# A change to a kernel

A Trainium2 kernel in raw Bass. Each change is traced through the code before it is run; then its result is given, and at the end why.

## The inputs

From the reference program:

~~~python
D_MODEL = 1024
BATCH = 1
SEQ = 128
DEPTH = 2
DEC_BATCH = 1
DEC_SEQ = 256
PAST_LEN = 128
GRID_W = 64
C_CONV = 256
CONV_W = 31
C_FNO = 256
FNO_GROUPS = 4
FNO_GW = C_FNO // FNO_GROUPS
N_HEADS = 8
HEAD_DIM = 64
C_RWKV = N_HEADS * HEAD_DIM
G_RANK = 128
W_RANK = 64
A_RANK = 64
N_DIR = 2
N_BRANCH = 3
D_FF = 2816
N_EXPERTS = 8
TOP_K = 2
D_FF_E = 1408
N_DENSE = (DEPTH + 1) // 2
N_MOE = DEPTH // 2
RMS_EPS = 1e-6
LN_EPS = 1e-5
GN_EPS = 64e-5
OFF_CONV = 0
OFF_FNO = OFF_CONV + 2 * C_CONV
OFF_RWKV = OFF_FNO + C_FNO
N_SHIFT = 3 * C_RWKV + G_RANK + N_DIR * (W_RANK + A_RANK)
OFF_GATE = OFF_RWKV + N_SHIFT
D_IN = OFF_GATE + N_BRANCH * D_MODEL
kernel_name = "hybrid_conv_fnet_rwkv7_diffusion_step"
~~~

## The kernel

This version passes the check below. Parts that the changes do not touch are left out, as marked.

~~~python
from contextlib import ExitStack
import numpy as np
import concourse.bass as bass
from concourse import mybir
P = 128
DM, DEPTH = 1024, 2
TP, TS = 128, 256
T = TP + TS
SEG = ((0, TP), (TP, T))
KD = DM // P
GRID, CONV_W = 64, 31
CC, CF, CR = 256, 256, 512
HD, NH = 64, 8
# ... lines 14 to 22 left out
DFF, KF = 2816, 22
BRANCHES = (1, 0, 2)
NE, DE, KE = 8, 1408, 11
CHUNKS = ((0, 512), (512, 512), (1024, 384))
# ... lines 27 to 33 stand in the diff
NPC = len(E_PIECES)
E_RAW, E_PARTS = NPC // 2, 4
E_AHEAD = E_PARTS - 1
assert NPC % E_RAW == 0 and NPC % E_PARTS == 0
CHUNK_PIECES = KD
NCODE = 3 * NE
E_RAW_AT = 25640
NJOB = 16
DECAY = float(np.exp(-0.5))
# ... lines 43 to 45 left out
I32 = mybir.dt.int32
# ... lines 47 to 49 left out
AX = mybir.AxisListType
def tables():
# ... lines 52 to 57 left out
    out["code"] = np.tile(np.arange(24), (P, 1))
# ... lines 59 to 66 left out
    for name, n in (("p", TP), ("s", TS)):
        t = np.arange(n)
        ang = 2 * np.pi * (np.outer(t, t) % n) / n
        scale = 1.0 / np.sqrt(n * HD)
        both = np.stack([np.cos(ang), -np.sin(ang)]) * scale
        out["time_" + name] = both.reshape(2, n // P, P, n).transpose(2, 1, 0, 3).reshape(P, -1)
    s, t = np.arange(C)[:, None], np.arange(C)[None, :]
    both = []
# ... lines 75 to 87 left out
FIRST = ("ident", "ones", "before", "iota", "code", "token", "eps")
def table_columns():
    at, n = {}, 0
    for k, v in tables().items():
        at[k] = (n, v.shape[1])
        n += v.shape[1]
    return at, n
VEC = {
    "A": (("dw_w", 62), ("dw_b", 2), ("conv_ln_g", 2), ("conv_ln_b", 2), ("norm1", 8), ("norm2", 8)),
    "B": (("b_ada", 48), ("shift_mu", 15), ("dec_w0", 8), ("iclr_a0", 8), ("k_k", 4), ("k_a", 4),
# ... lines 98 to 104 stand in the diff
    return 0 if c in (2, 5) else 1 if c % 3 == 0 else 2
def starts(d):
    return (0, 2) if d == 0 else (1, 5)
def nxt(d, c):
# ... lines 109 to 118 left out
def e_transposes(pe, s, transpose, psum, eprod, i, c):
# ... lines 120 to 122 left out
    k0, kn = DOWN[c]
    for k in range(kn):
        last = transpose(psum[6 + c % 2][:, k * P:(k + 1) * P], eprod[:, (k0 + k) * P:(k0 + k + 1) * P])
    last.then_inc(s("e_pT_full"), 1)
def e_turned(psum, parts_, c):
    k0, kn = DOWN[c]
    src = psum[6 + c % 2][:, 0:kn * P].rearrange("p (k s) -> p k s", k=kn)
    return (src,) + tuple(p[:, k0:k0 + kn, :] for p in parts_)
def e_landed(n):
    return f"e_first{n}" if n < E_AHEAD else f"e_in{n % E_RAW}"
def e_rest(eng, s, e_raw, e_w, i, n):
    _, _, kn, _, w = E_PIECES[n % NPC]
    eng.wait_ge(s("e_rounded"), i * NPC + n + 1)
    wr, wl = (p[:, 0:kn * w] for p in e_w[n % E_PARTS])
    eng.tensor_tensor(wl, e_raw[n % E_RAW][:, 0:kn * w], wr.bitcast(F32), ALU.subtract).then_inc(s("e_rest"), 1)
def build(nc, dram, outs, marks):
    yp, ys, new_state = outs
    tcol, ncols = table_columns()
    with ExitStack() as ctx:
# ... lines 142 to 144 left out
        psum = [ctx.enter_context(nc.psum_tensor(f"bank{i}", [P, 512], F32)) for i in range(8)]
        used = {}
        def cut(name, start, n):
            used[name] = (start, start + n)
            assert start + n <= TOTAL, (name, start + n)
            return nc.alloc_sbuf_tensor_at(name, [P, n], F32, offset=base + 4 * start, align_bytes=4)[:, :]
        def parts(name, w, k, *starts):
            return [nc.alloc_sbuf_tensor_at(f"{name}_{part}", [P, k * w], F32R, offset=base + 4 * start, align_bytes=4)[:, :]
                    .rearrange("p (k t) -> p k t", k=k) for part, start in zip(("rounded", "rest"), starts)]
# ... lines 154 to 167 left out
        low_end = o
# ... lines 169 to 239 left out
        w_parts = [parts(f"weights{i}", P, 4, at_("St") + 1024 * i, at_("St") + 1024 * i + 512) for i in range(NSLOT)]
        branch_parts = [parts("fnp", T, 2, at_("low"), used["cq"][1]), parts("cvp", T, 2, at_("hT"), at_("hT") + 2 * T),
                        parts("yp", T, NM, at_("hT") + 4 * T, at_("Y"))]
        ring_r = [parts(f"ring{i}", 2 * SLOT // 4, 2, at_(f"ring{i}"))[0].rearrange("p a b -> p (a b)") for i in range(RING)]
        wide = [parts(f"wide{i}", P, 4, at_("hT") + 512 * i)[0] for i in range(3)]
        o = low_end
        htok = cut("htok", o, 3 * DM).rearrange("p (j d) -> p j d", j=3)
        hT_parts = parts("htoken", DM, 3, o, o + 3 * DM)
        h_sums = cut("h_sums", o, 3 * DM).rearrange("p (j d) -> p j d", j=3)
        hgt = cut("hgt", o + 3 * DM, DM); o += 6 * DM
# ... lines 250 to 259 stand in the diff
        esig = cut("esig", o, 512); o += 512
# ... lines 261 to 266 stand in the diff
        assert o <= E_RAW_AT
        o = E_RAW_AT
        e_raw = [cut(f"e_raw{i}", o + i * DM, DM) for i in range(E_RAW)]; o += E_RAW * DM
        e_w = [[p[:, 0, :] for p in parts(f"e_w{i}", DM, 1, o + 2 * i * DM, o + (2 * i + 1) * DM)] for i in range(E_PARTS)]
        assert o + 2 * E_PARTS * DM <= ROUTER
        BELOW_NORM = min(n for n in range(E_RAW) if used[f"e_raw{n}"][1] > used["sq"][0])
        assert used["e_raw0"][0] >= used["z"][0] + 2 * KD * T
        def tab(name):
            a, n = tcol[name]
            return first[:, a:a + n] if name in FIRST else second[:, a - n_first:a - n_first + n]
        ident, ones, heads, before, iota = (tab(k) for k in ("ident", "ones", "heads", "before", "iota"))
        pair_mask = tab("pair_mask").rearrange("p (d w) -> p d w", d=2)
        level_mask = tab("level_mask").rearrange("p (l w) -> p l w", l=2 * LEVELS)
        time_p = tab("time_p").rearrange("p (j k n) -> p j k n", j=1, k=2)
        time_s = tab("time_s").rearrange("p (j k n) -> p j k n", j=2, k=2)
        eps = {v: tab("eps")[:, i:i + 1] for i, v in enumerate((1e-6, 1e-5, 64e-5))}
# ... lines 283 to 288 left out
                    r += n
        def v(name, l, i=0, n=1):
            g, r = vat[name, l]
# ... lines 292 to 297 stand in the diff
            def __init__(self, name):
                self.h, self.n = ctx.enter_context(nc.semaphore(name)), 0
        def sem(name):
            if name not in sems:
                sems[name] = Sem(name)
            return sems[name]
        def at(name, *key):
            return sem(name).h, marks.get((name,) + key, 1)
        class Counts:
            def __init__(self, steps):
                self.steps = steps
            def up(self, name, *key, by=1):
                s = sem(name)
                s.n += by
                marks[(name,) + key] = s.n
                if by == 1:
                    self.last = (s.h, s.n)
                return s.h, by
            def step(self):
                return self.up(self.steps)
            def read(self, *job):
                name = f"bank_free{marks.get(('bank',) + job, 0)}"
                self.last = at(name, *job)
                return sem(name).h, 1
            def fill(self, *job):
                return self.up(f"bank_full{marks[('bank',) + job]}", *job)
            def latest(self):
                return self.last
        def bank(*job):
            return psum[marks.get(("bank",) + job, 0)]
        def filled(*job):
            return at(f"bank_full{marks.get(('bank',) + job, 0)}", *job)
# ... lines 330 to 332 left out
        def cols(w, c0, n, k0=0, k=4):
# ... lines 334 to 378 left out
        def tile_pieces(job, block, h, halves=range(2)):
# ... lines 380 to 415 left out
        def _(sp):
            S = Counts("sync_step")
            for n, (key, (src, k, w), last) in enumerate(blocks):
                if key == ("z", 0, 3, 0):
                    sp.dma_start(second, dram["tables"][:, n_first:ncols]).then_inc(*S.up("second_in", by=16))
                if key == ("z", 0, 5, 0):
                    sti = st_in.rearrange("p (h k) -> p h k", h=NH)
                    for d in range(2):
                        sp.dma_start(sti[64 * d:64 * d + 64, :, :], dram["state_rwkv"][0, 0, d].rearrange("h v k -> v h k"))\
                            .then_inc(*S.up("st_in", 0, by=16))
                    sp.dma_start(wrt, dram["w_router"][0].rearrange("(k p) e -> p k e", p=P)).then_inc(*S.up("router_in", by=16))
                    sp.dma_start(brt[0:NE, :], dram["b_router"].rearrange("o e -> e o")).then_inc(*S.up("router_in", by=16))
                if key[0] == "z" and key[2:] == (2, 0):
                    l = key[1]
                    if l > 0:
                        sp.wait_ge(*filled("gup", l - 1, 3))
                    for i, src_ in enumerate((dram["dec_up"][l].rearrange("d r c -> (d r) c"),
                                              dram["iclr_up"][l].rearrange("d r c -> (d r) c"), dram["g_up"][l])):
                        sp.dma_start(low[:, i, :], src_).then_inc(*S.up("low_in", l, by=16))
                if n >= RING:
                    prev = blocks[n - RING][2]
                    if blocks[n - RING][0] in last_piece:
                        sp.wait_ge(*at("rest_ready", *last_piece[blocks[n - RING][0]]))
                    elif prev[0] == "ada":
                        sp.wait_ge(*at("block_used", *prev))
                    else:
                        sp.wait_ge(*filled(*prev))
                dst = ring[n % RING][:, 0:k * w].rearrange("p (k n) -> p k n", k=k)
                sp.dma_start(dst, src).then_inc(*S.up(f"block_in{n % RING}", *key, by=16))
            sp.wait_ge(*at("x_parts", "merged", DEPTH - 1, 3))
            def expert_weights(e, job):
                for n, (name, k0, kn, c0, w) in enumerate(E_PIECES):
                    if job is None and n == BELOW_NORM:
                        sp.wait_ge(*at("h2_ready", DEPTH - 1))
                    if n >= E_RAW and job is None:
                        sp.wait_ge(sem("e_rest").h, n - E_RAW + 1)
                    elif n >= E_RAW:
                        sp.wait_ge(sem("e_rest").h, job * NPC + n - E_RAW + 1)
                    elif job is not None:
                        sp.wait_ge(sem("e_rest").h, (job - 1) * NPC + n - E_RAW + NPC + 1)
                    src = dram[name][0, e].rearrange("(k p) n -> p k n", p=P)[:, k0:k0 + kn, c0:c0 + w]
                    dst = e_raw[n % E_RAW][:, 0:kn * w].rearrange("p (k n) -> p k n", k=kn)
                    sp.dma_start(dst, src).then_inc(sem(e_landed(n)).h, 16)
            expert_weights(0, None)
            sp.wait_ge(*at("jobs_ready"))
            jobs = sp.value_load(rt_i[0:1, 0:1], min_val=NE, max_val=NJOB)
# ... lines 462 to 469 stand in the diff
            E = Counts("pe_step")
            jobs = [0]
            uses = [0] * 8
# ... lines 473 to 487 left out
            def mm(out, lhsT, rhs, start, stop):
                return pe.matmul(out, lhsT, rhs, start=start, stop=stop)
# ... lines 490 to 940 left out
            s = lambda name: sem(name).h
            pe.sem_inc(s("e_used"), 2)
# ... lines 943 to 947 left out
            def turn_tokens(ks):
                for k in ks:
# ... lines 950 to 953 left out
                    last.then_inc(*E.fill("htok", k))
            def h2_pair(g):
                return sem("h2_ready").h, marks.get(("h_even", DEPTH - 1, 1, g), 1)
# ... lines 957 to 969 left out
            pe.sem_inc(s("e_used"), E_PARTS - 2)
# ... lines 971 to 989 left out
            def e_piece(i, n, x, k_out):
                _, k0, kn, _, w = E_PIECES[n]
                pe.wait_ge(s("e_rest"), i * NPC + n + 1)
# ... lines 993 to 1015 left out
            def slots(i):
                for j in range(3):
                    last = transpose(psum[4][:, j * P:(j + 1) * P], sel[:, j, :].bitcast(F32))
                last.then_inc(s("e_selT_full"), 1)
# ... lines 1020 to 1033 stand in the diff
            for k in range(6):
                pe.wait_ge(*at("htok_rounded", k))
            pe.wait_ge(s("e_sel"), 1)
            for h in range(2):
                gather(h, 0)
            for k in range(6):
                pe.wait_ge(*drained("htok", k))
            for h in range(2):
                gather(h, 1)
# ... lines 1043 to 1081 stand in the diff
                        gate_col = mods[:, DEPTH - 1, 40 + 4 * half + k, t:t + 1].broadcast_to([P, P])
# ... lines 1083 to 1089 stand in the diff
            a = act.activation
            for i, name in enumerate(("c_ctx", "c")):
                act.dma_start(crow[8 * i:8 * i + 8, :], flat(dram[name]).rearrange("(r c) -> r c", c=P))\
                    .then_inc(*E.up("crow_in", by=16))
            act.dma_start(first, dram["tables"][:, 0:n_first]).then_inc(*E.up("first_in", by=16))
            for j in range(3):
                src = dram["x_prompt"][0] if j == 0 else dram["x_sample"][0][(j - 1) * P:j * P, :]
                act.dma_start(xin[:, j, :], src).then_inc(*E.up("x_in", by=16))
            def rows_in(l):
                for g in (2 * l, 2 * l + 1):
                    r = 0
                    for name, n in VEC["AB"[g % 2]]:
                        act.dma_start(rows[r:r + n, g, :], flat(dram[name][l]).rearrange("(r c) -> r c", c=P))\
                            .then_inc(*E.up(f"rows_in{l}", by=16))
                        r += n
            def load_state(l):
                sti = st_in.rearrange("p (h k) -> p h k", h=NH)
                for d in range(2):
                    act.dma_start(sti[64 * d:64 * d + 64, :, :], dram["state_rwkv"][0, l, d].rearrange("h v k -> v h k"))\
                        .then_inc(*E.up("st_in", l, by=16))
# ... lines 1110 to 1115 left out
            act.wait_ge(*at("zeroed", "stat"))
# ... lines 1117 to 1121 left out
            for k in range(KD):
                act.wait_ge(*filled("xt", k))
                a(xT[:, k, :], bank("xt", k)[:, 0:T], ACT.Copy).then_inc(*E.read("xt", k))
            def ada_copies(l, groups):
                for g in groups:
                    act.wait_ge(*at("block_used", "ada", l, 4 * g + 3, 1))
                    a(ada_at[l, g], psum[4 + g][:, :], ACT.Copy).then_inc(*E.up("ada_copied", l, g))
# ... lines 1129 to 1148 left out
            def convert(n):
# ... lines 1150 to 1157 left out
                a(w_parts[n % NSLOT][0], raw, ACT.Copy).then_inc(*E.up("rounded_ready", *key))
# ... lines 1159 to 1170 left out
            def rounded(phase, l, g, src):
                a(h_parts[phase][0][:, 2 * g:2 * g + 2, :], src, ACT.Copy).then_inc(*E.up("x_rounded", phase, l, g))
            s = lambda name: sem(name).h
            def e_round(i, n0, n1):
                for n in range(n0, n1):
                    _, _, kn, _, w = E_PIECES[n % NPC]
                    act.wait_ge(s("e_used"), i * NPC + n + 1)
                    if n % NPC < E_AHEAD:
                        act.wait_ge(s(e_landed(n % NPC)), i * 16 + 16 * (n // NPC + 1))
                    elif n % E_RAW < E_AHEAD:
                        act.wait_ge(s(e_landed(n)), i * 16 + 16)
                    else:
                        act.wait_ge(s(e_landed(n)), i * (16 * NPC // E_RAW) + 16 * (n // E_RAW + 1))
                    a(e_w[n % E_PARTS][0][:, 0:kn * w], e_raw[n % E_RAW][:, 0:kn * w], ACT.Copy).then_inc(s("e_rounded"), 1)
# ... lines 1185 to 1200 left out
            for l in range(DEPTH):
# ... lines 1202 to 1225 left out
                def key_gain(d):
                    ag = tmp4[1] if d == 0 else agn1
                    for m in range(NM):
                        ins = a(gain[:, m * T:(m + 1) * T] if d == 0 else BK[:, 1, m, :], ag[:, m * T:(m + 1) * T], ACT.Identity, bias=oneka[:, m:m + 1],
                                scale=v("k_a", l, m))
# ... lines 1231 to 1342 left out
                def branch_convert(pos, m):
# ... lines 1344 to 1348 left out
                    a(high, raw, ACT.Copy).then_inc(*E.up("branch_high", l, pos, m))
# ... lines 1350 to 1356 left out
                for i in range(3 * KD):
# ... lines 1358 to 1400 left out
                    if b_ == 2 and m > 0:
                        act.wait_ge(*at("gated", l, 2, m - 1))
                        a(h_parts["merged"][0][:, m - 1, :], merged[m - 1], ACT.Copy).then_inc(*E.up("m_rounded", l, m - 1))
                act.wait_ge(*at("gated", l, 2, KD - 1))
                a(h_parts["merged"][0][:, KD - 1, :], merged[KD - 1], ACT.Copy).then_inc(*E.up("m_rounded", l, KD - 1))
# ... lines 1406 to 1448 left out
            def round_tokens(ks):
                for k in ks:
                    act.wait_ge(*filled("htok", k))
                    flatk = hT_parts[0].rearrange("p j d -> p (j d)")[:, k * 512:(k + 1) * 512]
                    a(flatk, bank("htok", k)[:, :], ACT.Copy).then_inc(*E.up("htok_rounded", k))
# ... lines 1454 to 1457 left out
            for i in range(2):
                a(rt[:, R_P + 3 * i:R_P + 3 * i + 3], rt[:, R_D:R_D + 3], ACT.Sigmoid, scale=1.0 if i == 0 else -1.0)\
                    .then_inc(*E.up("weights_ready", i))
            round_tokens(range(2, 6))
            def e_gathered():
                for h in range(2):
                    act.wait_ge(s("e_gather"), h + 1)
                    a(hgt0[:, h * 512:(h + 1) * 512], psum[2 + h][:, :], ACT.Copy).then_inc(s("e_hgt"), 1)
            def e_hG_round(i):
                for h in range(2):
                    act.wait_ge(s("e_hT_full"), i * 2 + h + 1)
                    a(hG[0][:, 4 * h:4 * h + 4, :], psum[h][:, :].rearrange("p (k s) -> p k s", k=4), ACT.Copy)\
                        .then_inc(s("e_hG_rounded"), 1)
            e_gathered()
            act.dma_start(fin_row, dram["final_norm"].rearrange("(o d) -> o d", o=1).broadcast_to([P, DM]))\
# ... lines 1473 to 1480 stand in the diff
                    a(dst, src, ACT.Copy).then_inc(s("e_pT"), 1)
                done = E_AHEAD
                for c, (c0, n) in enumerate(CHUNKS):
                    e_round(i, done, CHUNK_PIECES * (c + 1) + E_PARTS - 1)
                    done = CHUNK_PIECES * (c + 1) + E_PARTS - 1
# ... lines 1486 to 1506 stand in the diff
                a(htok[:, j, :], yacc[:, j, :], ACT.Square, accum_out=stat[:, 84 + j:85 + j]).then_inc(*E.up("y_squared", j))
                act.wait_ge(*at("y_squared", j))
                a(stat[:, 88 + j:89 + j], stat[:, 84 + j:85 + j], ACT.Sqrt, bias=eps[1e-6], scale=1.0 / DM)\
                    .then_inc(*E.up("y_root", j))
            for j in range(3):
                act.wait_ge(*at("y_ready", j))
                dst = yp[0] if j == 0 else ys[0][(j - 1) * P:j * P, :]
                act.dma_start(dst, yacc[:, j, :]).then_inc(*E.up("out_stored", "y", j, by=16))
        @block.vector
        def _(dve):
            E = Counts("dve_step")
            tt, ts, stt = dve.tensor_tensor, dve.tensor_scalar, dve.scalar_tensor_tensor
            M, A, SUB = ALU.mult, ALU.add, ALU.subtract
# ... lines 1520 to 1523 left out
            def scaled_x(l, which, g):
                row = bank("norm_row", l, which)[:, 0:T]
# ... lines 1526 to 1549 left out
            def residual(job, l, gate, which):
                for m in range(KD):
# ... lines 1552 to 1560 left out
                    if job(m)[0] == "fdown":
                        if m < 4:
                            ins.then_inc(sem(f"bank_free{m}").h, 1)
# ... lines 1564 to 1580 left out
            def modulation(l, groups):
# ... lines 1582 to 1591 left out
                for which, g, name in ((0, 0, "norm1"), (1, 2, "norm2")):
                    for s_ in range(2 if g in groups else 0):
                        stt(modAs[:, l, which, :, s_], mods[:, l, 24 * which + 8:24 * which + 16, s_], 1.0,
                            v(name, l, 0, 8), A, M).then_inc(*E.up("modA_ready", l, which))
            for l in range(DEPTH):
                def mixes():
                    mu = v("shift_mu", l, 0, NZ)
                    ts(mix[:, 0, 0:NZ], mu, -1.0, 1.0, M, A).then_inc(*E.step())
                    ts(mix[:, 1, 0:NZ], mu, 0.5, None, M).then_inc(*E.step())
                    ts(oneka, v("k_a", l, 0, 4), -1.0, 1.0, M, A).then_inc(*E.step())
# ... lines 1602 to 1612 left out
                def mix_tiles(m0, n, done=None):
# ... lines 1614 to 1617 left out
                    tt(sh[:, :, 1:T - 1], zz[:, :, 0:T - 2], zz[:, :, 2:T], A).then_inc(*E.step())
# ... lines 1619 to 1622 left out
                    for m in range(m0, m0 + n):
                        ts(z[:, m, :], z[:, m, :], mix[:, 0, m:m + 1], None, M).then_inc(*E.step())
                    dve.wait_ge(*E.latest())
                    for m in range(m0, m0 + n):
                        ins = stt(z[:, m, :], shifted[:, m - m0, :], mix[:, 1, m:m + 1], z[:, m, :], M, A)
                        ins.then_inc(*(E.up(done, l) if done and m == m0 + n - 1 else E.step()))
# ... lines 1629 to 1830 left out
                dve.tensor_reduce(stat[:, 0:24], Yh, AX.X, A).then_inc(*E.step())
                dve.wait_ge(*E.latest())
                ts(stat[:, 0:24], stat[:, 0:24], 1.0 / HD, None, M).then_inc(*E.step())
# ... lines 1834 to 1884 left out
                tt(yT, yT, tmp4[2].rearrange("p (m t) -> p m t", m=NM), A).then_inc(*E.step())
# ... lines 1886 to 1923 left out
            def group(a_, n, inner=NE):
                return rt[:, a_:a_ + n * inner].rearrange("p (j e) -> p j e", e=inner)
# ... lines 1926 to 1928 left out
            ts(lgT[0:NE, :], bank("logit")[0:NE, 0:T], brt[0:NE, 0:1], None, A).then_inc(*E.read("logit"))
# ... lines 1930 to 1932 left out
            for j in range(3):
                dve.max(rt[:, R_MX + 8 * j:R_MX + 8 * j + 8], lg[:, 8 * j:8 * j + 8]).then_inc(*E.step())
            dve.wait_ge(*E.latest())
            mx = group(R_MX, 3)
            tt(rt[:, R_D:R_D + 3], mx[:, :, 0], mx[:, :, 1], SUB).then_inc(*E.step())
# ... lines 1938 to 1941 left out
            dve.tensor_copy(rt[:, R_IF:R_IF + 24], rt[:, R_IX:R_IX + 24].bitcast(U32)).then_inc(*E.step())
            dve.wait_ge(*E.latest())
            code8 = tab("code")[:, 0:NE]
            for i in range(2):
                tt(group(R_OH + 24 * i, 3), code8.rearrange("p (j e) -> p j e", j=1).broadcast_to([P, 3, NE]),
                   group(R_IF, 3)[:, :, i:i + 1].broadcast_to([P, 3, NE]), ALU.is_equal).then_inc(*E.step())
            dve.wait_ge(*E.latest())
            tt(rt[:, 0:24], rt[:, R_OH:R_OH + 24], rt[:, R_OH + 24:R_OH + 48], A).then_inc(*E.up("chosen_ready"))
            def token_rests(ks):
                for k in ks:
                    dve.wait_ge(*at("htok_rounded", k))
                    hi, lo = (p_.rearrange("p j d -> p (j d)")[:, k * 512:(k + 1) * 512] for p_ in hT_parts)
                    tt(lo, bank("htok", k)[:, :], hi.bitcast(F32), SUB).then_inc(*E.read("htok", k))
            token_rests(range(1))
# ... lines 1956 to 1966 stand in the diff
            dve.wait_ge(*E.latest())
# ... lines 1968 to 1973 stand in the diff
            dve.wait_ge(*filled("rank"))
            rk = rt[:, R_RK:R_RK + 24]
            stt(rk, bank("rank")[:, 0:24], 1.0, rt[:, 0:24], A, M).then_inc(*E.step())
            cnt = rt[:, R_CNT:R_CNT + 8]
            dve.tensor_copy(cnt, bank("rank")[:, 24:32]).then_inc(*E.read("rank"))
            dve.wait_ge(*E.latest())
            for t in range(3):
                ts(by_slot(R_SL)[:, :, t, :], group(R_RK, 3), -1.0 - P * t, None, A).then_inc(*E.step())
            def select_slots(code):
                for j in range(3):
                    ins = ts(sel[:, j, :], iota, rt[:, code(R_SL + 24 * j)], None, ALU.is_equal)
# ... lines 1985 to 1990 stand in the diff
            dve.wait_ge(*E.latest())
            dve.tensor_tensor_scan(rt[:, R_PS:R_PS + 16], ones[:, 0:16], fl, 0.0, M, A).then_inc(*E.step())
            dve.wait_ge(*E.latest())
            tt(rt[:, R_PS:R_PS + 16], rt[:, R_PS:R_PS + 16], fl, M).then_inc(*E.step())
            jl = rt[:, R_JL:R_JL + 17]
            dve.wait_ge(*E.latest())
            dve.tensor_reduce(jl[:, 0:1], rt[:, R_PS:R_PS + 16], AX.X, ALU.max).then_inc(*E.step())
            dve.wait_ge(*E.latest())
            ts(jl[:, 0:1], jl[:, 0:1], float(NE), None, A).then_inc(*E.step())
            dve.tensor_copy(jl[:, 1:9], code8).then_inc(*E.step())
            extra = group(R_TM, 8, 16)
            tt(extra, rt[:, R_PS:R_PS + 16].rearrange("p (q i) -> p q i", q=1).broadcast_to([P, 8, 16]),
               tab("code")[:, 1:9].rearrange("p (q i) -> p q i", i=1).broadcast_to([P, 8, 16]), ALU.is_equal).then_inc(*E.step())
            dve.wait_ge(*E.latest())
            tt(extra, extra, tab("code")[:, 8:24].rearrange("p (q i) -> p q i", q=1).broadcast_to([P, 8, 16]), M).then_inc(*E.step())
            dve.wait_ge(*E.latest())
            dve.tensor_reduce(jl[:, 9:17], extra, AX.X, A).then_inc(*E.step())
            dve.wait_ge(*E.latest())
            t1 = rt[:, R_TM:R_TM + 17]
            ts(t1, jl, float(NE), -float(NE), ALU.is_ge, M).then_inc(*E.step())
            ts(rt[:, R_TM + 32:R_TM + 49], jl, float(2 * NE), -float(NE), ALU.is_ge, M).then_inc(*E.step())
            dve.wait_ge(*E.latest())
            tt(t1, t1, rt[:, R_TM + 32:R_TM + 49], A).then_inc(*E.step())
            dve.wait_ge(*E.latest())
            tt(t1, t1, jl, A).then_inc(*E.step())
# ... lines 2016 to 2031 stand in the diff
                for h in range(2):
                    dve.wait_ge(s("e_hG_rounded"), i * 2 + h + 1)
                    tt(hG[1][:, 4 * h:4 * h + 4, :], psum[h][:, :].rearrange("p (k s) -> p k s", k=4),
# ... lines 2035 to 2041 stand in the diff
                for n in range(n0, n1):
                    e_rest(dve, s, e_raw, e_w, i, n)
# ... lines 2044 to 2075 stand in the diff
                    done = CHUNK_PIECES * (c + 1) + E_PARTS - 1
                    dve.wait_ge(s("e_sig"), i * 3 + c + 1)
                    tt(esig[:, 0:n], esig[:, 0:n], psum[2 * (c % 2)][:, 0:n], M).then_inc(s("e_silu"), 1)
                    dve.wait_ge(s("e_silu"), i * 3 + c + 1)
                    tt(eprod[:, c0:c0 + n], esig[:, 0:n], psum[2 * (c % 2) + 1][:, 0:n], M).then_inc(s("e_prod"), 1)
                    if c > 0:
# ... lines 2082 to 2100 stand in the diff
            def finished(j):
                dve.wait_ge(*at("y_root", j))
                dve.reciprocal(stat[:, 92 + j:93 + j], stat[:, 88 + j:89 + j]).then_inc(*E.step())
                dve.wait_ge(*E.latest())
                stt(yacc[:, j, :], yacc[:, j, :], stat[:, 92 + j:93 + j], fin_row, M, M).then_inc(*E.up("y_ready", j))
# ... lines 2106 to 2112 left out
        def _(pool):
# ... lines 2114 to 2132 left out
            pool.memset(stat[:, 94:95], 0.0).then_inc(*E.up("zeroed", "stat"))
            for l in range(DEPTH):
# ... lines 2135 to 2165 left out
                add_square(l, 1, 0, 4)
                if l % 2 == 0:
                    rests(("fg", l), ("fu", l), ("fd", l), count=NSLOT)
# ... lines 2169 to 2181 stand in the diff
            pool.wait_ge(s("e_gather"), 2)
            for j in range(3):
                pool.tensor_tensor(h_sums[:, j, :], hT_parts[0][:, j, :].bitcast(F32), hT_parts[1][:, j, :].bitcast(F32), ALU.add)\
                    .then_inc(*E.up("row_summed"))
# ... lines 2186 to 2199 stand in the diff
        "ffn_w_gate", "ffn_w_up", "ffn_w_down", "w_router", "b_router",
        "moe_w_gate", "moe_w_up", "moe_w_down", "final_norm"]
_OUTS = [(1, TP, DM), (1, TS, DM), (1, DEPTH, 2, NH, HD, HD)]
def kernel(**inputs):
# ... lines 2204 to 2208 left out
    for _ in range(2):
        nc = bacc.Bacc("TRN2", target_bir_lowering=False, num_devices=1)
        dram = {n: nc.dram_tensor(f"in_{n}", a.shape, F32, kind="ExternalInput").ap() for n, a in arrays.items()}
        outs = [nc.dram_tensor(f"out_{i}", s, F32, kind="ExternalOutput").ap() for i, s in enumerate(_OUTS)]
# ... lines 2213 to 2215 left out
~~~

## The check

Each version is built for the chip and then run in the instruction-level simulator with its race detector on. The run must end, and the outputs must be finite and agree with the reference within bounds. A version can fail by a data race, a semaphore race, a deadlock, NaN or inf, wrong values, a read of memory that it has not written, or a refusal by the build. The simulator fills memory that was never written with NaN and refuses most reads of bytes that still belong to an earlier tile.

## Change 1, to the kernel above

~~~diff
--- before.py
+++ after.py
@@ -27,7 +27,6 @@
 DOWN = ((0, 4), (4, 4), (8, 3))
 SELECT_AT, SLOTS_AT, ROWS_AT, GATHERED_AT = 20, 20, 25, 31
 HTOK_BANK = (0, 1, 4, 5, 6, 7)
-SCATTER_AT = (3, 5, 7, 9, 11, 13)
 E_PIECES = [(which, 2 * k, 2, c0, n) for c0, n in CHUNKS for which in ("moe_w_gate", "moe_w_up") for k in range(KD // 2)]
 E_PIECES += [("moe_w_down", k, 1, 0, DM) for k in range(KE - 1)]
 E_PIECES += [("moe_w_down", KE - 1, 1, h * DM // 2, DM // 2) for h in range(2)]
@@ -98,7 +97,8 @@
           ("r_k", 4), ("gn_g", 4), ("gn_b", 4)),
 }
 R_LG, R_MX, R_IX, R_IF, R_D, R_P, R_OH = 24, 48, 72, 96, 120, 124, 132
-R_CW, R_RK, R_CNT, R_SL, R_FL, R_PS, R_JL, R_TM = 180, 252, 276, 284, 356, 372, 388, 408
+R_CW, R_RK, R_CNT, R_SL, R_FL, R_PS, R_JL, R_TM = 620, 252, 276, 284, 356, 372, 388, 408
+R_TR = 764
 def steps(d):
     return ((2,), (0, 3), (1, 4), (5,)) if d == 0 else ((5,), (1, 4), (0, 3), (2,))
 def u_slot(c):
@@ -250,10 +250,11 @@
         hG = parts("hG", P, KD, o, o + DM); o += 2 * DM
         eprod = cut("eprod", o, DE); o += DE
         hgt0 = cut("hgt0", used["eprod"][0], DM)
-        ey = [p_[:, 0, :] for p_ in parts("ey", DM, 1, o, o + DM)]; o += 2 * DM
+        ey = [p_[:, 0, :] for p_ in parts("ey", DM, 1, o, o + DM)]
+        ey_row = cut("ey_row", o, DM); o += 2 * DM
         eprodT = parts("eprodT", P, KE, o, o + DE); o += 2 * DE
         sel, selT = parts("sel", P, 3, o, o + 3 * P); o += 6 * P
-        wsel = cut("wsel", o, 6).rearrange("p (j w) -> p j w", w=2); o += 6
+        wsel = cut("wsel", o, 9).rearrange("p (j w) -> p j w", w=3); o += 9
         wslot = cut("wslot", o, 1); o += 1
         wnext = cut("wnext", o, 1); o += 1
         rows_at = cut("rows_at", o, 1).bitcast(I32); o += 1
@@ -261,6 +262,8 @@
         lgT = cut("lgT", used["esig"][0], T)
         rt = cut("rt", o, 900); o += 900
         rt_i = rt[:, 560:600].bitcast(I32)
+        row_next, row_slot = rt[:, 600:601], rt[:, 601:602].bitcast(I32)
+        chosen = cut("chosen", low_end, 6 * DM).rearrange("p (j k d) -> p j k d", j=3, k=2)
         yacc = cut("yacc", used["hT"][0], 3 * DM).rearrange("p (j d) -> p j d", j=3)
         xtok = cut("xtok", used["xT"][0], 3 * DM).rearrange("p (j d) -> p j d", j=3)
         fin_row = cut("fin_row", o, DM); o += DM
@@ -292,6 +295,7 @@
             return vec[:, g, r + i:r + i + n]
         def gsig(i):
             return tmp4[3 if i % 8 >= 4 else 0][:, (i % 4) * T:(i % 4 + 1) * T]
+        out_rows = nc.dram_tensor("out_rows", [2 * T + 1, DM], F32, kind="Internal").ap()
         h_rows = nc.dram_tensor("h_rows", [T, DM], F32, kind="Internal").ap()
         sems = {}
         class Sem:
@@ -462,8 +466,6 @@
             with sp.Fori(1, jobs) as j:
                 e = sp.value_load(rt_i[0:1, bass.ds(j + 1, 1)], min_val=0, max_val=NE - 1)
                 expert_weights(e, j)
-            for n in range(E_AHEAD):
-                sp.sem_inc(sem(e_landed(n)).h, 16)
             sp.wait_ge(sem("out_stored").h, 16 * 7)
         @block.tensor
         def _(pe):
@@ -1020,14 +1022,14 @@
             def slot_rows(i):
                 pe.wait_ge(s("e_wsel"), i + 1)
                 for j in range(3):
-                    last = mm(psum[2][:, 0:2], sel[:, j, :].bitcast(F32), wsel[:, j, :], j == 0, j == 2)
+                    last = mm(psum[2][:, 0:3], sel[:, j, :].bitcast(F32), wsel[:, j, :], j == 0, j == 2)
                 last.then_inc(s("e_slot_full"), 1)
-            def scatter(i, n_):
+            def scatter(n_):
                 j, half = divmod(n_, 2)
                 if n_ == 0:
-                    pe.wait_ge(s("e_ey"), i * 2 + 2)
+                    pe.wait_ge(s("e_ey"), 2)
                 if n_ >= 2:
-                    pe.wait_ge(s("e_sc_done"), i * 6 + n_ - 1)
+                    pe.wait_ge(s("e_sc_done"), n_ - 1)
                 cols_ = slice(half * 512, (half + 1) * 512)
                 mm(psum[6 + half][:, :], selT[:, j, :], ey[0][:, cols_], True, False)
                 mm(psum[6 + half][:, :], selT[:, j, :], ey[1][:, cols_], False, True).then_inc(s("e_sc"), 1)
@@ -1043,39 +1045,39 @@
             turn_gathered(True)
             slot_rows(0)
             pe.wait_ge(*at("jobs_ready"))
-            njobs = pe.value_load(rt_i[0:1, 0:1], min_val=NE, max_val=NJOB)
-            with pe.Fori(0, njobs) as i:
+            more = pe.value_load(rt_i[0:1, 34:35], min_val=NE - 1, max_val=NJOB - 1)
+            def job(i, last):
                 pe.wait_ge(s("e_hG"), i * 2 + 2)
                 for c in range(3):
                     pe.wait_ge(s("e_prod"), i * 3 + 3 + (1 if c == 2 else 0))
-                    if c == 2:
+                    if c == 2 and last:
                         slots(i)
                     for n in range(c * CHUNK_PIECES, (c + 1) * CHUNK_PIECES):
                         which = int(E_PIECES[n][0] == "moe_w_up")
                         e_piece(i, n, hG, lambda k, c0: (psum[2 * (c % 2) + which], k == 0, k == KD - 1))
-                        if n in SCATTER_AT:
-                            scatter(i, SCATTER_AT.index(n))
-                        if n == SLOTS_AT:
+                        if n == SLOTS_AT and not last:
                             pe.wait_ge(s("e_prod"), i * 3 + 5)
                             slot_rows(i + 1)
-                    if c == 1:
-                        pe.wait_ge(s("e_sc_done"), i * 6 + 6)
                     if c > 0:
                         e_transposes(pe, s, transpose, psum, eprod, i, c - 1)
                 for n in range(3 * CHUNK_PIECES, NPC):
                     k0 = E_PIECES[n][1]
-                    if k0 == 0:
-                        pe.wait_ge(s("e_selT"), i * 2 + 2)
+                    if k0 == 0 and last:
+                        pe.wait_ge(s("e_selT"), 1)
+                    if k0 == 0 and not last:
+                        pe.wait_ge(s("e_eyr"), i * 2 + 2)
                     if k0 == DOWN[1][0]:
                         e_transposes(pe, s, transpose, psum, eprod, i, 2)
                     for c in range(3):
                         if k0 == DOWN[c][0]:
                             pe.wait_ge(s("e_pT_rest"), i * 3 + c + 1)
                     e_piece(i, n, eprodT, lambda k, c0: (psum[4 + (E_PIECES[n][3] + c0) // 512], k == 0, k == KE - 1))
-                    if n == GATHERED_AT:
+                    if n == GATHERED_AT and not last:
                         pe.wait_ge(s("e_rows_in"), i * 16 + 16)
                         turn_gathered(False)
-            pe.wait_ge(s("e_hG"), njobs * 2 + 2)
+            with pe.Fori(0, more) as i:
+                job(i, False)
+            job(more, True)
             for t in range(2):
                 for half in range(2):
                     for k in range(4):
@@ -1083,7 +1085,7 @@
                         last = mm(psum[2 * t + half][:, k * P:(k + 1) * P], gate_col, ident, True, True)
             last.then_inc(*E.up("gate_rows"))
             for n_ in range(6):
-                scatter(njobs, n_)
+                scatter(n_)
         @block.scalar
         def _(act):
             E = Counts("act_step")
@@ -1473,8 +1475,8 @@
                 .then_inc(*E.up("fin_row_in", by=16))
             e_hG_round(0)
             act.wait_ge(*at("jobs_ready"))
-            njobs = act.value_load(rt_i[0:1, 0:1], min_val=NE, max_val=NJOB)
-            with act.Fori(0, njobs) as i:
+            more = act.value_load(rt_i[0:1, 34:35], min_val=NE - 1, max_val=NJOB - 1)
+            def job(i, last):
                 def e_turn(c):
                     act.wait_ge(s("e_pT_full"), i * 3 + c + 1)
                     src, dst, _ = e_turned(psum, eprodT, c)
@@ -1486,21 +1488,31 @@
                     act.wait_ge(s("e_used"), i * NPC + E_PARTS + CHUNK_PIECES * (c + 1))
                     act.wait_ge(s("e_prod"), i * 3 + 3 + c)
                     a(esig[:, 0:n], psum[2 * (c % 2)][:, 0:n], ACT.Sigmoid).then_inc(s("e_sig"), 1)
+                    if c == 1 and last:
+                        act.wait_ge(s("e_selT_full"), 1)
+                        a(selT, psum[4][:, 0:3 * P].rearrange("p (j s) -> p j s", j=3), ACT.Copy).then_inc(s("e_selT"), 1)
                     if c == 1:
-                        act.wait_ge(s("e_selT_full"), i + 1)
-                        a(selT, psum[4][:, 0:3 * P].rearrange("p (j s) -> p j s", j=3), ACT.Copy).then_inc(s("e_selT"), 1)
                         act.wait_ge(s("e_rows_at"), i + 1)
-                        a(wslot, wnext, ACT.Copy).then_inc(s("e_selT"), 1)
+                        a(wslot, wnext, ACT.Copy).then_inc(s("e_wslot"), 1)
                     if c > 0:
                         e_turn(c - 1)
                 e_round(i, done, done + 4)
                 e_turn(2)
-                e_round(i, done + 4, GATHERED_AT + E_PARTS)
-                e_hG_round(i + 1)
-                e_round(i, GATHERED_AT + E_PARTS, NPC + E_AHEAD)
+                if not last:
+                    e_round(i, done + 4, GATHERED_AT + E_PARTS)
+                    e_hG_round(i + 1)
+                    e_round(i, GATHERED_AT + E_PARTS, NPC + E_AHEAD)
+                else:
+                    e_round(i, done + 4, NPC)
+                act.wait_ge(s("e_wslot"), i + 1)
+                act.wait_ge(s("e_saved"), i + 1)
                 act.wait_ge(s("e_used"), i * NPC + E_PARTS + NPC)
                 for half in range(2):
-                    a(ey[0][:, half * 512:(half + 1) * 512], psum[4 + half][:, :], ACT.Copy, scale=wslot).then_inc(s("e_eyr"), 1)
+                    a((ey[0] if last else ey_row)[:, half * 512:(half + 1) * 512], psum[4 + half][:, :], ACT.Copy, scale=wslot)\
+                        .then_inc(s("e_eyr"), 1)
+            with act.Fori(0, more) as i:
+                job(i, False)
+            job(more, True)
             root_table()
             for j in range(3):
                 act.wait_ge(*at("y_sum", j))
@@ -1956,11 +1968,13 @@
             s = lambda name: sem(name).h
             by_slot = lambda a_: rt[:, a_:a_ + 72].rearrange("p (j t e) -> p j t e", j=3, t=3)
             def select_weights(code):
-                for j in range(3):
-                    ins = dve.tensor_copy(wsel[:, j, 0:1], rt[:, code(R_CW + 24 * j)])
-                return ins
+                both = rt[:, R_CW:R_CW + 144].rearrange("p (w j c) -> p w j c", w=2, j=3)[:, :, :, code(0)]
+                return dve.tensor_copy(wsel[:, :, 0:3:2].rearrange("p j (w c) -> p w j c", c=1), both)
             for i in range(2):
                 dve.wait_ge(*at("weights_ready", i))
+            dve.tensor_copy(rt[:, R_TR:R_TR + 24], rt[:, R_OH + 24:R_OH + 48]).then_inc(*E.step())
+            ts(rt[:, R_TR + 24:R_TR + 27], tab("token")[:, 0:3], 2.0, 1.0, M, A).then_inc(*E.step())
+            dve.wait_ge(*E.latest())
             for i in range(2):
                 oh = group(R_OH + 24 * i, 3)
                 tt(oh, oh, group(R_P + 3 * i, 3, 1).broadcast_to([P, 3, NE]), M).then_inc(*E.step())
@@ -1968,6 +1982,8 @@
             first_, second_ = (rt[:, R_OH + 24 * i:R_OH + 24 * i + 24].rearrange("p (j t e) -> p j t e", j=3, t=1)
                                .broadcast_to([P, 3, 3, NE]) for i in range(2))
             tt(by_slot(R_CW), first_, second_, A).then_inc(*E.step())
+            tt(by_slot(R_CW + 72), rt[:, R_TR:R_TR + 24].rearrange("p (j t e) -> p j t e", j=3, t=1).broadcast_to([P, 3, 3, NE]),
+               rt[:, R_TR + 24:R_TR + 27].rearrange("p (j t e) -> p j t e", j=3, t=1).broadcast_to([P, 3, 3, NE]), A).then_inc(*E.step())
             dve.wait_ge(*E.latest())
             dve.tensor_copy(wsel[:, :, 1], tab("token")[:, 0:3]).then_inc(*E.step())
             select_weights(lambda at_: slice(at_, at_ + 1)).then_inc(s("e_wsel"), 1)
@@ -1985,6 +2001,7 @@
                 return ins
             dve.wait_ge(*E.latest())
             select_slots(lambda at_: slice(at_, at_ + 1)).then_inc(s("e_sel"), 1)
+            token_rests(range(1, 6))
             fl = rt[:, R_FL:R_FL + 16]
             for t in range(2):
                 ts(fl[:, 8 * t:8 * t + 8], cnt, float(P * (t + 1)), None, ALU.is_gt).then_inc(*E.step())
@@ -2016,16 +2033,14 @@
             dve.wait_ge(*E.latest())
             dve.tensor_copy(rt_i[:, 1:17], t1[:, 1:17]).then_inc(*E.step())
             dve.tensor_copy(rt_i[:, 0:1], jl[:, 0:1]).then_inc(*E.step())
+            ts(rt_i[:, 34:35], jl[:, 0:1], -1.0, None, A).then_inc(*E.step())
             dve.tensor_copy(rt_i[:, 17:34], jl).then_inc(*E.up("jobs_ready"))
-            token_rests(range(1, 6))
-            dve.wait_ge(*at("zeroed", "yacc"))
-            dve.wait_ge(*at("zeroed", "wslot"))
             dve.wait_ge(*at("jobs_ready"))
             dve.sem_inc(s("e_prod"), 3)
             dve.sem_inc(s("e_eyr"), 2)
-            def add_output(i, n_):
+            def add_output(n_):
                 j, half = divmod(n_, 2)
-                dve.wait_ge(s("e_sc"), i * 6 + n_ + 1)
+                dve.wait_ge(s("e_sc"), n_ + 1)
                 dst = yacc[:, j, half * 512:(half + 1) * 512]
                 tt(dst, dst, psum[6 + half][:, :], A).then_inc(s("e_sc_done"), 1)
             def hG_rest(i):
@@ -2035,7 +2050,7 @@
                        hG[0][:, 4 * h:4 * h + 4, :].bitcast(F32), SUB).then_inc(s("e_hG"), 1)
             def output_rest(i):
                 for half in range(2):
-                    dve.wait_ge(s("e_eyr"), i * 2 + half + 1)
+                    dve.wait_ge(s("e_eyr"), i * 2 + half + 3)
                     cols_ = slice(half * 512, (half + 1) * 512)
                     stt(ey[1][:, cols_], psum[4 + half][:, :], wslot, ey[0][:, cols_].bitcast(F32), M, SUB).then_inc(s("e_ey"), 1)
             def e_rests(i, n0, n1):
@@ -2044,32 +2059,38 @@
             hG_rest(0)
             dve.wait_ge(s("e_rest"), 1)
             e_rests(0, 1, E_AHEAD)
-            njobs = dve.value_load(rt_i[0:1, 0:1], min_val=NE, max_val=NJOB)
+            more = dve.value_load(rt_i[0:1, 34:35], min_val=NE - 1, max_val=NJOB - 1)
+            def chosen_sums():
+                for j in range(3):
+                    dve.wait_ge(*at("rows_stored", "chosen"))
+                    tt(yacc[:, j, :], chosen[:, j, 0, :], chosen[:, j, 1, :], A).then_inc(*E.up("chosen_sum", j))
             def slot_values(i):
                 dve.wait_ge(s("e_slot_full"), i + 1)
                 dve.tensor_copy(rows_at, psum[2][:, 1:2])
+                dve.tensor_copy(row_next, psum[2][:, 2:3])
                 dve.tensor_copy(wnext, psum[2][:, 0:1]).then_inc(s("e_rows_at"), 1)
             slot_values(0)
-            with dve.Fori(0, njobs) as i:
+            def job(i, last):
                 def e_turn_rest(c):
                     dve.wait_ge(s("e_pT"), i * 3 + c + 1)
                     src, rounded_, dst = e_turned(psum, eprodT, c)
                     tt(dst, src, rounded_.bitcast(F32), SUB).then_inc(s("e_pT_rest"), 1)
                 done = E_AHEAD
-                output_rest(i)
                 for c, (c0, n) in enumerate(CHUNKS):
-                    for n_ in range(3 * c, 3 * c + 3 if c < 2 else 6):
-                        e_rests(i, done, SCATTER_AT[n_] + E_AHEAD)
-                        done = SCATTER_AT[n_] + E_AHEAD
-                        add_output(i, n_)
-                    if c == 2:
+                    if c == 2 and last:
                         e_rests(i, done, SELECT_AT)
-                        dve.wait_ge(s("e_selT_full"), i + 1)
+                        done = SELECT_AT
+                        chosen_sums()
+                    if c == 2 and not last:
+                        e_rests(i, done, SELECT_AT)
                         code = dve.value_load(rt_i[0:1, bass.ds(i + 19, 1)], min_val=0, max_val=NCODE - 1)
                         select_slots(lambda at_: bass.ds(code + at_, 1))
                         select_weights(lambda at_: bass.ds(code + at_, 1)).then_inc(s("e_wsel"), 1)
                         e_rests(i, SELECT_AT, ROWS_AT)
-                        dve.wait_ge(s("e_selT"), i * 2 + 2)
+                        dve.wait_ge(s("e_wslot"), i + 1)
+                        dve.wait_ge(s("e_saved"), i + 1)
+                        dve.tensor_copy(row_slot, row_next).then_inc(s("e_row_slot"), 1)
+                        dve.wait_ge(s("e_row_slot"), i + 1)
                         slot_values(i + 1)
                         done = ROWS_AT
                     e_rests(i, done, CHUNK_PIECES * (c + 1) + E_PARTS - 1)
@@ -2082,19 +2103,25 @@
                         e_turn_rest(c - 1)
                 e_rests(i, done, done + 4)
                 e_turn_rest(2)
-                e_rests(i, done + 4, GATHERED_AT + E_PARTS)
-                hG_rest(i + 1)
-                e_rests(i, GATHERED_AT + E_PARTS, NPC + E_AHEAD)
-            output_rest(njobs)
+                if not last:
+                    e_rests(i, done + 4, GATHERED_AT + E_PARTS)
+                    hG_rest(i + 1)
+                    e_rests(i, GATHERED_AT + E_PARTS, NPC + E_AHEAD)
+                else:
+                    e_rests(i, done + 4, NPC)
+            with dve.Fori(0, more) as i:
+                job(i, False)
+            job(more, True)
+            output_rest(more)
             dve.wait_ge(*at("gate_rows"))
             dve.wait_ge(*at("fin_row_in"))
             dve.wait_ge(*drained("xtok", 2, 1))
             def scaled(j):
                 for half in range(2):
-                    add_output(njobs, 2 * j + half)
+                    add_output(2 * j + half)
                 for half in range(2):
                     y = yacc[:, j, half * 512:(half + 1) * 512]
-                    dve.wait_ge(s("e_sc_done"), njobs * 6 + 2 * j + half + 1)
+                    dve.wait_ge(s("e_sc_done"), 2 * j + half + 1)
                     tt(y, y, psum[2 * (j > 0) + half][:, :], M).then_inc(*E.step())
                 dve.wait_ge(*E.latest())
                 tt(yacc[:, j, :], yacc[:, j, :], xtok[:, j, :], A).then_inc(*E.up("y_sum", j))
@@ -2169,13 +2196,12 @@
                     x_rests("ffn", l)
                     rests(("fg", l), ("fu", l), ("fd", l), first=NSLOT)
             pool.wait_ge(*filled("o", DEPTH - 1, KD - 1))
-            for zero in (ey[0], ey[1], selT):
-                pool.memset(zero.bitcast(F32), 0.0).then_inc(*E.step())
-            pool.memset(wslot, 0.0).then_inc(*E.up("zeroed", "wslot"))
+            pool.memset(ey_row, 0.0).then_inc(*E.up("zeroed", "row"))
+            pool.wait_ge(*at("zeroed", "row"))
+            for n in range(2 * T // P):
+                pool.dma_start(out_rows[n * P:(n + 1) * P, :], ey_row).then_inc(*E.up("rows_stored", by=16))
+            pool.dma_start(out_rows[2 * T:2 * T + 1, :], ey_row[0:1, :]).then_inc(*E.up("rows_stored", by=16))
             e_rest(pool, lambda name: sem(name).h, e_raw, e_w, 0, 0)
-            for k in range(6):
-                pool.wait_ge(*filled("htok", k))
-            pool.memset(yacc, 0.0).then_inc(*E.up("zeroed", "yacc"))
             for k in range(6):
                 pool.wait_ge(*drained("htok", k))
             s = lambda name: sem(name).h
@@ -2186,14 +2212,22 @@
                 pool.wait_ge(*at("row_summed"))
                 pool.dma_start(h_rows[j * P:(j + 1) * P, :], h_sums[:, j, :]).then_inc(*E.up("rows_stored", by=16))
             pool.wait_ge(*at("rows_stored"))
+            pool.sem_inc(s("e_saved"), 1)
             pool.wait_ge(*at("jobs_ready"))
-            njobs = pool.value_load(rt_i[0:1, 0:1], min_val=NE, max_val=NJOB)
-            with pool.Fori(0, njobs) as i:
+            more = pool.value_load(rt_i[0:1, 34:35], min_val=NE - 1, max_val=NJOB - 1)
+            with pool.Fori(0, more) as i:
                 pool.wait_ge(s("e_rows_at"), i + 2)
                 pool.wait_ge(s("e_hT_full"), i * 2 + 2)
                 pool.sem_inc(s("e_rows_go"), 1)
                 pool.indirect_dma_start(hgt, None, h_rows, bass.IndirectOffsetOnAxis(rows_at, 0))\
                     .then_inc(s("e_rows_in"), 16)
+                pool.wait_ge(s("e_row_slot"), i + 1)
+                pool.wait_ge(s("e_eyr"), i * 2 + 4)
+                pool.sem_inc(s("e_rows_go"), 1)
+                pool.indirect_dma_start(out_rows, bass.IndirectOffsetOnAxis(row_slot, 0), ey_row, None).then_inc(s("e_stored"), 16)
+                pool.wait_ge(s("e_stored"), i * 16 + 16)
+                pool.sem_inc(s("e_saved"), 1)
+            pool.dma_start(chosen, out_rows[1:2 * T + 1, :].rearrange("(j p k) d -> p j k d", j=3, k=2)).then_inc(*E.up("rows_stored", "chosen", by=16))
 _INS = ["x_prompt", "x_sample", "state_rwkv", "c", "c_ctx", "norm1", "norm2", "w_ada", "b_ada", "w_in",
         "dw_w", "dw_b", "conv_ln_g", "conv_ln_b", "w_conv_out", "w_fno_out", "shift_mu", "g_up",
         "dec_w0", "dec_up", "iclr_a0", "iclr_up", "k_k", "k_a", "r_k", "gn_g", "gn_b", "w_rwkv_out", "w_o",
~~~

### Trace

1. Diff in order.
   - `SCATTER_AT` goes.
   - `R_CW` moves to 620, and `R_TR` = 764 is new.
   - `ey_row` is an F32 alias of `ey[0]`, and `wsel` grows from 6 to 9 columns.
   - `row_next` and `row_slot` are `rt` columns 600 and 601. `chosen` is 6·DM words at `low_end`. DRAM `out_rows` has 2T+1 = 769 rows.
   - SP drops its `e_landed` increments.
   - PE: `slot_rows` writes 3 columns of bank 2; `scatter` (banks 6, 7) runs only at the end; loops run `more` = jobs−1 trips, then `job(more, True)`.
   - ACT: `e_wslot`, `e_saved`, and the target `ey_row` or `ey[0]`.
   - DVE: row codes, earlier `token_rests`, `rt_i[34]`, `chosen_sums`, `e_row_slot`.
   - Pool: zeroes `out_rows`, scatters rows once per trip (`e_stored`, `e_saved`), then loads `chosen`.

2. Space in `rt`. `R_CW` takes 620..763 (144 words) and `R_TR` 764..790, under 900. `rt_i` spans 560..599, so `rt_i[34]` is column 594 and columns 600, 601 lie outside it. `extra` ends at 536. The total of `o` before `assert o <= E_RAW_AT` grows by 3 words; it cannot be formed because `low_end` is left out.

3. Row numbers. `R_TR` copies the second-choice one-hot before the weights multiply it, with `dve.wait_ge(*E.latest())` between. `R_TR+24` holds 2·token+1. The sum gives 1..768. An empty slot has an all-zero `sel` column, so it gets row 0 with weight 0. Row 0 repeats inside one scatter; the Trainium skill says one of the duplicates lands. `chosen` starts at row 1, so row 0 is never read. The load maps row 1+256j+2p+k to `chosen[p,j,k]`, matching token 128j+p if the `token` table holds that (its definition is left out).

4. `select_weights`. The source `(w j c)` with c = 24, indexed by `code(0)`, is [P,2,3,1]. The destination `wsel[:, :, 0:3:2]` rearranged is [P,2,3,1], with w = 0 in column 0 and w = 1 in column 2. Column 1 still holds the token. The matmul's right side is 3 fp32 columns. Both operands are SBUF with four dimensions, ordinary for a DVE copy.

5. Zeroing `out_rows`. The memset of `ey_row` is waited by `at("zeroed", "row")`. Then 6+1 DMAs and 3 `h_rows` DMAs add 16 each: 160. The unkeyed `rows_stored` mark is overwritten until the third `h_rows` store, so it is 160, the full sum. Only then `pool.sem_inc(s("e_saved"), 1)`. ACT's first write of `ey_row` waits `e_saved` ≥ 1. Closed.

6. `e_saved` by trips. Job 0 wants 1. Job i wants i+1, reached after store i−1 (`e_stored` i·16 is waited). Last job `more` wants more+1, that is 1 plus `more` trips. The same value guards DVE's overwrite of `row_slot`, so store i−1 has finished reading its offsets.

7. `row_next`, `row_slot`, `wnext`. `slot_values(0)` writes them for job 0. In job i, DVE waits `e_wslot` ≥ i+1 (ACT has copied `wnext`), copies `row_next` to `row_slot`, waits `e_row_slot` ≥ i+1, then runs `slot_values(i+1)`. Is `row_next` stale on the same-engine read? Between its write and its read lie chunk 0 and 1 products with `dve.wait_ge(s("e_silu"), ...)` on later DVE instructions; the Trainium skill's VectorE page says a semaphore or an intervening op removes the staleness. `rows_at` is rewritten after gather i−1: PE waited `e_rows_in` in job i−1 before the `slot_rows` whose `e_slot_full` DVE awaits.

8. Removed waits on `e_selT_full` and `e_selT`. Could DVE overwrite `sel` or `wsel` while PE reads them? Their readers for job i are `slot_rows(i)` and, for job 0, the earlier gathers. DVE waited `e_slot_full` ≥ i+1 before reaching that write. The last job's `slots` reads the `sel` written in job more−1, after `e_wsel`, and DVE writes none in the last job.

9. Banks 4 and 5. `e_eyr` starts at 2. In job i PE waits i·2+2 before down writes, so ACT's copies of job i−1 are over. Last job: `slots` writes bank 4 after `e_prod` ≥ i·3+4. That product needs `e_sig` of chunk 0, which ACT issues after its two copies, so banks 4, 5 are free. Then `e_selT` ≥ 1 guards the first down matmul. `output_rest(more)` waits more·2+3 and +4: exactly the last job's two increments, and it then reads a bank ACT has left.

10. Banks 6 and 7, and 0 to 3. The mid-job scatters are gone with their `e_sc_done` waits. Final scatters follow `e_pT_rest` ≥ i·3+3 for the last transposes and `e_ey` ≥ 2. `scatter(n_)` for n_ = 2 waits 1, for 5 waits 4, against one increment per `add_output`. Gate rows lose the `e_hG` wait, but the last job does no `turn_gathered`; banks 0 and 1 were last read by chunk 2's product, whose output `eprod` the chunk 2 transpose needs. Its wait is in the left-out lines 120 to 122.

11. Rounding counts. Last job: ACT and DVE reach 27, then 31, then NPC = 36, so nothing asks for a next job's pieces. The removed SP increments fed only that. Non-last jobs go to 39, with SP loading jobs 1..jobs−1. DVE's last chunk 2 goes 19, 20, then 27; no index is skipped.

12. Could DVE and ACT block each other in chunk 2? Piece 24 needs `e_used` for n = 24, that is 25 = 4+21, given by piece 20 before `slot_rows(i+1)`. `e_wsel` i+2 was already raised. `e_wslot` comes in ACT's chunk 1. Pool trip i waits `e_rows_at` i+2, `e_row_slot` i+1 and `e_eyr` i·2+4, all from job i without the store. No cycle.

13. `chosen` overlays `htok`, both `hT_parts`, `h_sums`, `hgt`. Who still reads `hgt` at the load? The last `turn_gathered(False)` follows piece 31 of job more−1; ACT's `e_eyr` for it follows `e_used` of all 36 pieces, and TensorE matmuls complete in program order per the Trainium skill's TensorE page. Pool waited that `e_eyr`. `h_sums` was stored by 160. The load follows the last `e_stored` wait. DVE waits 176 for all 16 increments. ACT writes `htok` only after `y_sum`, past every `chosen_sums` read.

14. `yacc` loses its memset. Each j is written whole by `chosen_sums`, and `add_output` comes far later behind DVE self-waits. Tokens of the last job have zero rows in `out_rows`, and the matmul scatter supplies them once; others get their rows once.

15. `token_rests(range(1, 6))` moves ahead of `jobs_ready`. It waits `htok_rounded`; ACT's `round_tokens(range(2, 6))` precedes its `jobs_ready` wait, and PE gates `jobs_ready` only after the gathers. `rt_i[34]` is written before the `jobs_ready` increment on the in-order DVE.

16. No fault was met. The riskiest access is the load of `chosen` over `hgt` and the freshly scattered rows; `pool.wait_ge(s("e_stored"), i * 16 + 16)` after the `e_eyr` wait closes it. Remaining doubt lies in the unformed space total, builder handling of the new patterns and duplicate row 0, and left-out lines. The forecast is a pass.

Verdict before the run: it passes the check (chance of passing: 80 in 100).

### Result

The version passed the check. It also gave the right result on a Trainium2 chip.

## Why change 1 passed

A near version failed with a semaphore race:

~~~text
SemaphoreRace: DVE (I-18078) waits for semaphore $250 chosen_in >= 64, which can be met by Pool (I-19116) (incremented it to 16), Pool (I-19119) (incremented it to 32), Pool (I-19122) (incremented it to 48), Pool (I-19125) (incremented it to 64) and also by Pool (I-19122) (incremented it to 48), Pool (I-19125) (incremented it to 64), Pool (I-19128) (incremented it to 80), Pool (I-19131) (incremented it to 96): on hardware the wait may pass after either.
~~~

From that version to this one (the hunks that bear on the fault; 10 others are left out):

~~~diff
--- before.py
+++ after.py
@@ -2057,44 +2061,12 @@
             e_rests(0, 1, E_AHEAD)
             more = dve.value_load(rt_i[0:1, 34:35], min_val=NE - 1, max_val=NJOB - 1)
-            def rows_of_tokens():
-                six = lambda a_: rt[:, a_:a_ + 6]
-                by_choice = lambda a_: rt[:, a_:a_ + 6].rearrange("p (i j) -> p i j", i=2)
-                expert = group(R_IF, 3)[:, :, 0:2].rearrange("p j i -> p i j")
-                for i in range(2):
-                    tt(group(R_OH2 + 24 * i, 3), code8.rearrange("p (j e) -> p j e", j=1).broadcast_to([P, 3, NE]),
-                       group(R_IF, 3)[:, :, i:i + 1].broadcast_to([P, 3, NE]), ALU.is_equal).then_inc(*E.step())
-                dve.wait_ge(*E.latest())
-                for i in range(2):
-                    tt(group(R_OH2 + 24 * i, 3), group(R_OH2 + 24 * i, 3), group(R_RK, 3), M).then_inc(*E.step())
-                dve.wait_ge(*E.latest())
-                dve.tensor_reduce(six(R_RANK), group(R_OH2, 6), AX.X, A).then_inc(*E.step())
-                dve.wait_ge(*E.latest())
-                ts(six(R_TILE), six(R_RANK), float(P), None, ALU.is_gt).then_inc(*E.step())
-                ts(six(R_CODE), six(R_RANK), float(2 * P), None, ALU.is_gt).then_inc(*E.step())
-                dve.wait_ge(*E.latest())
-                tt(six(R_TILE), six(R_TILE), six(R_CODE), A).then_inc(*E.step())
-                dve.wait_ge(*E.latest())
-                stt(by_choice(R_CODE), by_choice(R_TILE), float(NE), expert, M, A).then_inc(*E.step())
-                ts(six(R_ROW), six(R_TILE), -float(P), -1.0, M, A).then_inc(*E.step())
-                dve.wait_ge(*E.latest())
-                tt(six(R_ROW), six(R_ROW), six(R_RANK), A).then_inc(*E.step())
-                dve.wait_ge(*E.latest())
-                stt(six(R_ROW), six(R_CODE), float(P), six(R_ROW), M, A).then_inc(*E.step())
-                ts(six(R_LAST), six(R_CODE), rt[:, bass.ds(more + (R_JL + 1), 1)], None, ALU.is_equal).then_inc(*E.step())
-                dve.wait_ge(*E.latest())
-                ts(six(R_TILE), six(R_ROW), -1.0, float(NCODE * P), M, A).then_inc(*E.step())
-                dve.wait_ge(*E.latest())
-                tt(six(R_TILE), six(R_TILE), six(R_LAST), M).then_inc(*E.step())
-                dve.wait_ge(*E.latest())
-                tt(six(R_ROW), six(R_ROW), six(R_TILE), A).then_inc(*E.step())
-                dve.wait_ge(*E.latest())
-                dve.tensor_copy(token_rows, six(R_ROW)).then_inc(*E.up("token_rows"))
             def chosen_sums():
                 for j in range(3):
-                    dve.wait_ge(*at("chosen_in", j + 3))
-                    tt(yacc[:, j, :], chosen[:, j, :], chosen[:, 3 + j, :], A).then_inc(*E.up("chosen_sum", j))
+                    dve.wait_ge(*at("rows_stored", "chosen"))
+                    tt(yacc[:, j, :], chosen[:, j, 0, :], chosen[:, j, 1, :], A).then_inc(*E.up("chosen_sum", j))
             def slot_values(i):
                 dve.wait_ge(s("e_slot_full"), i + 1)
                 dve.tensor_copy(rows_at, psum[2][:, 1:2])
+                dve.tensor_copy(row_next, psum[2][:, 2:3])
                 dve.tensor_copy(wnext, psum[2][:, 0:1]).then_inc(s("e_rows_at"), 1)
             slot_values(0)
@@ -2226,7 +2197,9 @@
                     rests(("fg", l), ("fu", l), ("fd", l), first=NSLOT)
             pool.wait_ge(*filled("o", DEPTH - 1, KD - 1))
-            pool.memset(ey_row[0:1, :], 0.0).then_inc(*E.up("zeroed", "row"))
+            pool.memset(ey_row, 0.0).then_inc(*E.up("zeroed", "row"))
             pool.wait_ge(*at("zeroed", "row"))
-            pool.dma_start(out_rows[NCODE * P:NCODE * P + 1, :], ey_row[0:1, :]).then_inc(sem("e_stored").h, 16)
+            for n in range(2 * T // P):
+                pool.dma_start(out_rows[n * P:(n + 1) * P, :], ey_row).then_inc(*E.up("rows_stored", by=16))
+            pool.dma_start(out_rows[2 * T:2 * T + 1, :], ey_row[0:1, :]).then_inc(*E.up("rows_stored", by=16))
             e_rest(pool, lambda name: sem(name).h, e_raw, e_w, 0, 0)
             for k in range(6):
@@ -2240,4 +2213,5 @@
                 pool.dma_start(h_rows[j * P:(j + 1) * P, :], h_sums[:, j, :]).then_inc(*E.up("rows_stored", by=16))
             pool.wait_ge(*at("rows_stored"))
+            pool.sem_inc(s("e_saved"), 1)
             pool.wait_ge(*at("jobs_ready"))
             more = pool.value_load(rt_i[0:1, 34:35], min_val=NE - 1, max_val=NJOB - 1)
@@ -2248,14 +2222,11 @@
                 pool.indirect_dma_start(hgt, None, h_rows, bass.IndirectOffsetOnAxis(rows_at, 0))\
                     .then_inc(s("e_rows_in"), 16)
-                code = pool.value_load(rt_i[0:1, bass.ds(i + 18, 1)], min_val=0, max_val=NCODE - 1)
+                pool.wait_ge(s("e_row_slot"), i + 1)
                 pool.wait_ge(s("e_eyr"), i * 2 + 4)
-                pool.dma_start(out_rows[bass.ds(code * P, P), :], ey_row).then_inc(s("e_stored"), 16)
-            pool.wait_ge(s("e_stored"), more * 16 + 16)
-            pool.wait_ge(*at("token_rows"))
-            for k in range(2):
-                for j in range(3):
-                    n = 3 * k + j
-                    pool.indirect_dma_start(chosen[:, n, :], None, out_rows, bass.IndirectOffsetOnAxis(token_rows[:, n:n + 1], 0))\
-                        .then_inc(*E.up("chosen_in", n, by=16))
+                pool.sem_inc(s("e_rows_go"), 1)
+                pool.indirect_dma_start(out_rows, bass.IndirectOffsetOnAxis(row_slot, 0), ey_row, None).then_inc(s("e_stored"), 16)
+                pool.wait_ge(s("e_stored"), i * 16 + 16)
+                pool.sem_inc(s("e_saved"), 1)
+            pool.dma_start(chosen, out_rows[1:2 * T + 1, :].rearrange("(j p k) d -> p j k d", j=3, k=2)).then_inc(*E.up("rows_stored", "chosen", by=16))
 _INS = ["x_prompt", "x_sample", "state_rwkv", "c", "c_ctx", "norm1", "norm2", "w_ada", "b_ada", "w_in",
         "dw_w", "dw_b", "conv_ln_g", "conv_ln_b", "w_conv_out", "w_fno_out", "shift_mu", "g_up",
~~~

The easiest place to break was the final load of `chosen` and the sums that read it. Here one `pool.dma_start(chosen, ...)` raises `rows_stored`. The ten earlier DMAs on that semaphore (six zeroing blocks, one single row, three `h_rows` stores) total 160, and `pool.wait_ge(*at("rows_stored"))` waits for all of them before the job loop. Only the `chosen` load is then outstanding, so `dve.wait_ge(*at("rows_stored", "chosen"))`, which is 176, can be met in one way only.

The near version issued six indirect loads onto `chosen_in` with no wait between them, and DVE waited `at("chosen_in", j + 3)`, first 64. The message says the first four increments could meet it, and so could the last four. DVE might then read a block that has not landed. The rule is in the message and in the Trainium skill's DMA page: DMAs in flight that share a semaphore, with nothing ordering their increments, make a partial count ambiguous; only the full total is then safe.

The data behind the load are ordered as well. Each trip waits `pool.wait_ge(s("e_stored"), i * 16 + 16)` before raising `e_saved`, so every scatter has landed before the load, and ACT cannot refill `ey_row` nor DVE rewrite `row_slot` too early.

The trace in hindsight. The forecast was right. Step 13 decided it, with steps 5 and 6: 160 is the full sum before the load, 176 the full sum after it, and each scatter is waited. Step 13 gives the wait as all 16 increments of one DMA, but does not ask whether another DMA on `rows_stored` could fill the count; step 5 supplies that. Step 7 has one slip: `slot_values(0)` writes `rows_at`, `row_next` and `wnext`, but not `row_slot`, which DVE first writes inside job 0 by `dve.tensor_copy(row_slot, row_next)`. The ordering that step argues still holds. The result settles the doubts of step 16: space, the new access patterns and the repeated row 0 passed both the build and the simulator, and the chip gave the right result. Steps 2, 3 and 10 leaned on lines left out (`low_end`, the `token` table, the wait in `e_transposes`).

To carry over. When a change has DMAs share a completion semaphore, check that every increment a wait does not count is ordered after the wait or after the increments it counts, as otherwise a partial count can be met by different DMAs.
